# Second-level Strassen for the m6 product, with its right-hand operands staged in DRAM and streamed back through the e6 slots

A Trainium2 kernel in Tile, reviewed for correctness before it was run.

## The reference

~~~python
import numpy as np
def setup_inputs():
    m, k, n = 4096, 4096, 4096
    return {
        "a": np.random.randn(m, k).astype(np.float32),
        "b": np.random.randn(k, n).astype(np.float32),
        "bias": np.random.randn(n).astype(np.float32),
    }
def reference(a: np.ndarray, b: np.ndarray, bias: np.ndarray) -> np.ndarray:
    return np.tanh(np.matmul(a, b) + bias)
import numpy as _np_drawn
_drawn = setup_inputs
def setup_inputs():
    _np_drawn.random.seed(43460892)
    return _drawn()
~~~

## The kernel before

This version passed the check below.

~~~python
from contextlib import ExitStack
import concourse.bass as bass
import concourse.tile as tile
from concourse import mybir
from concourse._compat import with_exitstack
from concourse.bass import ds
P = 128
QP = 32
NB = 512
NCW = 2 * NB
T = 16
TB = 4
TP = T // 2
PLAIN = 3
WARM = 8
fp32 = mybir.dt.float32
fp16 = mybir.dt.float16
bf16 = mybir.dt.bfloat16
ADD = mybir.AluOpType.add
SUB = mybir.AluOpType.subtract
MUL = mybir.AluOpType.mult
TANH = mybir.ActivationFunctionType.Tanh
COPY = mybir.ActivationFunctionType.Copy
PRODUCTS = {
    0: ("m2", "s2", "b11"),
    2: ("m5", "s5", "b22"),
    4: ("m3", "a11", "d3"),
    5: ("m1", "s1", "d1"),
    6: ("m4", "a22", "d4"),
    8: ("m6", "s6", "e6"),
    10: ("m7", "s7", "e7"),
}
SLOTS = 7
LEAD = 3
FIRST = {0: 6, 2: 0, 4: 4, 5: 5, 6: 2, 8: 8, 10: 10}
LAST = (ds(0, 384), ds(384, 128))
TWICE = {1: ("m3", "m4"), 2: ("m3", "m4"), 3: ("m3", "m4")}
TWO = {"m3": ("a11", "d3", "c", 0), "m4": ("a22", "d4", "d", 1)}
PLACE = {
    "m3": {"s2": 0, "s5": 1, "s1": 2, "s6": 3, "s7": 0},
    "m4": {"s2": 1, "s5": 2, "s1": 0, "s6": 3, "s7": 1},
}
OVER = {"e6": (0, 1), "e7": (1, 0)}
HALF = (ds(0, NB // 2), ds(NB // 2, NB // 2))
QUADS = ("a11", "a12", "a21", "a22")
ORDER = "ABCCBAABCCBAABCCBAABCCBA"
ROWS = {"A": (0, 1), "B": (2, 3), "C": (4, 5)}
CTILES = (("e7_2", "e6_2"), ("e7_3", "e6_3"))
@with_exitstack
def kernel_body(
    ctx: ExitStack,
    tc: tile.TileContext,
    a: bass.AP,
    b: bass.AP,
    bias: bass.AP,
    out: bass.AP,
):
    nc = tc.nc
    M, K = a.shape
    K2, N = b.shape
    assert (M, K, K2, N) == (4096, 4096, 4096, 4096)
    NC = N // NCW
    NP = M // (2 * P)
    KQ = K // 4
    singles = ctx.enter_context(tc.tile_pool(name="singles", bufs=1))
    bops = ctx.enter_context(tc.tile_pool(name="bops", bufs=1))
    quads = ctx.enter_context(tc.tile_pool(name="quads", bufs=2))
    sums = ctx.enter_context(tc.tile_pool(name="sums", bufs=3))
    wide = ctx.enter_context(tc.tile_pool(name="wide", bufs=8))
    temps = ctx.enter_context(tc.tile_pool(name="temps", bufs=2))
    outs = ctx.enter_context(tc.tile_pool(name="outs", bufs=3))
    psum = ctx.enter_context(tc.tile_pool(name="psum", bufs=1, space=bass.MemoryType.PSUM))
    dram = ctx.enter_context(tc.tile_pool(name="dram", bufs=1, space=bass.MemoryType.DRAM))
    ctx.enter_context(tc.manual_schedule())
    def tt(out_, in0, in1, op):
        nc.vector.tensor_tensor(out=out_, in0=in0, in1=in1, op=op)
    zeros = singles.tile([P, NB], fp16, name="zeros")
    ident = singles.tile([P, P], fp16, name="ident")
    scratch = [dram.tile([P, 4, T, P], fp16, name=f"scratch_{i}") for i in range(NP)]
    def bank(n, s, what):
        two = items[n][2] is not None
        if what == "w":
            return banks[5 + 2 * (n % 2)]
        if what == "z":
            return banks[4 + 2 * (n % 2) + (s if two else 0)]
        return banks[(0 if what == "d" else 2) + (s if two else n % 2)]
    items = []
    for c in range(NC):
        order = list(range(NP)) if c % 2 == 0 else list(range(NP - 1, -1, -1))
        duo = tuple(order[:2])
        if c > 0:
            items += [(c, duo, 0, True), (c, duo, 1, True)]
        items += [(c, (i,), None, False) for i in order[2 if c else PLAIN:-2]]
        duo = tuple(reversed(order[-2:]))
        if c < NC - 1:
            items += [(c, duo, 0, False), (c, duo, 1, False)]
        else:
            items += [(c, (i,), None, False) for i in order[-2:]]
    early = {*range(5, NP)}
    partner, twos = {}, {}
    for c in TWICE:
        alone = [
            n for n, item in enumerate(items)
            if item[0] == c and item[2] is None and (c > 1 or item[1][0] in early)
        ]
        alone = alone[: len(alone) // 2 * 2]
        partner.update(zip(alone[::2], alone[1::2]))
        twos.update({n: [i for i in TWICE[c] if i == "m3" or n > alone[1]] for n in alone})
    second = {v: k for k, v in partner.items()}
    def by_two(n, what):
        return what in twos.get(n, ())
    def again(n):
        return items[n][3]
    def stays(n):
        return n + 2 < len(items) and items[n + 2][3]
    def natural(n):
        c, pairs, part, _ = items[n]
        return not again(n) and (c == 0 or (c == 1 and pairs[0] not in early))
    def kept(n):
        c, pairs, part, _ = items[n]
        return natural(n) and (c == 1 or pairs[0] in early)
    nat, aset = {}, {}
    def load_nat(n, r):
        c, pairs, part, _ = items[n]
        for u in range(2):
            if n < LEAD:
                tl = wide.tile([P, 4, KQ // 2], fp16, name="nat", tag="wide")
                for q in (0, 2, 1, 3):
                    src = a[ds((2 * pairs[0] + r) * P, P), ds(q * KQ + u * KQ // 2, KQ // 2)]
                    nc.gpsimd.dma_start(
                        out=tl[ds(q * QP, QP), :, :],
                        in_=src.rearrange("(mb p) k -> p mb k", p=QP),
                    )
            elif part is None:
                tl = wide.tile([P, 2, KQ], fp16, name="nat", tag="wide")
                for q in (0, 2, 1, 3):
                    src = a[ds((2 * pairs[0] + r) * P + u * 2 * QP, 2 * QP), ds(q * KQ, KQ)]
                    nc.gpsimd.dma_start(
                        out=tl[ds(q * QP, QP), :, :],
                        in_=src.rearrange("(mb p) k -> p mb k", p=QP),
                    )
            else:
                tl = wide.tile([P, 4, KQ // 2], fp16, name="nat", tag="wide")
                for q in (0, 2, 1, 3):
                    src = a[ds((2 * pairs[u] + r) * P, P), ds(q * KQ + part * KQ // 2, KQ // 2)]
                    nc.gpsimd.dma_start(
                        out=tl[ds(q * QP, QP), :, :],
                        in_=src.rearrange("(mb p) k -> p mb k", p=QP),
                    )
            nat[n, r, u] = tl
    def quad(n, name):
        if name not in aset[n]:
            aset[n][name] = quads.tile([P, T, P], fp16, name=name, tag=name)
        return aset[n][name]
    def transpose(dst, src, lowest):
        nb, tb = src.shape[2], src.shape[3] // QP
        split = [(0, nb, "P mb b (t x) -> P mb b t x")]
        if lowest:
            split = [(0, 1, "P mb b (x t) -> P mb b t x"), (1, nb - 1, split[0][2])]
        for b0, n, order in split:
            if n:
                nc.vector.transpose(
                    dst[:, ds(b0 * tb, n * tb), :].rearrange(
                        "P (b t) (mb p) -> P mb b t p", t=tb, p=QP
                    ),
                    src[:, :, ds(b0, n), :].rearrange(order, t=tb),
                )
    def turn(n, name, u):
        c, pairs, part, _ = items[n]
        r, h = int(name[1]) - 1, int(name[2]) - 1
        src = nat[n, r, u].rearrange("P mb (b h k) -> P mb b h k", h=2, k=TB * QP)[:, :, :, h, :]
        if part is None and n >= LEAD:
            dst = quad(n, name)[:, :, ds(u * 2 * QP, 2 * QP)]
        else:
            dst = quad(n, name)[:, ds(u * TP, TP), :]
        transpose(dst, src, h == 0 and not part and not (u and n < LEAD))
    def stored(n, name):
        c, pairs, part, _ = items[n]
        i = QUADS.index(name)
        if part is None:
            return [(quad(n, name), scratch[pairs[0]][:, i, :, :])]
        return [
            (quad(n, name)[:, ds(s * TP, TP), :], scratch[p][:, i, ds(part * TP, TP), :])
            for s, p in enumerate(pairs)
        ]
    def keep(n, name):
        if kept(n):
            for here, there in stored(n, name):
                nc.sync.dma_start(out=there, in_=here)
    def fetch(n, name):
        for here, there in stored(n, name):
            nc.sync.dma_start(out=here, in_=there)
    def asum(n, name, half=None):
        s = aset[n]
        x, y = {
            "s2": ("a21", "a22"), "s5": ("a12", "a11"), "s1": ("a22", "a11"),
            "s6": ("a21", "a11"), "s7": ("a22", "a12"),
        }[name]
        over = {"s6": "a21", "s7": "a12"}.get(name)
        if half == 1:
            pass
        elif over is None or stays(n):
            s[name] = sums.tile([P, T, P], fp16, name=name, tag="sum")
        else:
            s[name] = s[over]
        ts_ = ds(0, T) if half is None else ds(half * TP, TP)
        tt(s[name][:, ts_], s[x][:, ts_], s[y][:, ts_], SUB)
    bop, raw = {}, {}
    side = bops.tile([P, TB, NCW], fp16, name="side", tag="side")
    def new_bop(name, blk):
        if blk == 0 and name in ("b11", "e6"):
            bop[name, blk] = side[:, :, ds(0 if name == "b11" else NB, NB)]
        else:
            bop[name, blk] = bops.tile([P, TB, NB], fp16, name=f"{name}_{blk}", tag=f"{name}_{blk}")
        return bop[name, blk]
    def load_b(dst, c, blk, h, j, nt=TB):
        off = b.offset + (2 * blk + h) * TB * QP * N + c * NCW + j * NB
        dx, dt = (1, QP) if h or blk else (TB, 1)
        for t in range(0, TB, nt):
            for q in (0, 2, 1, 3):
                src = bass.AP(
                    tensor=b.tensor, offset=off + (q * KQ + t * dt) * N,
                    ap=[[dx * N, QP], [dt * N, nt], [1, NB]],
                )
                nc.gpsimd.dma_start(out=dst[ds(q * QP, QP), ds(t, nt)], in_=src)
    def load_raw(name, c, blk):
        raw[name, blk] = wide.tile([P, TB, NB], fp16, name=name, tag="wide")
        nt = TB // 2 if c == 2 and name == "b21" else TB
        load_b(raw[name, blk], c, blk, *((0, 1) if name == "b12" else (1, 0)), nt)
    def load_op(name, c, blk):
        load_b(new_bop(name, blk), c, blk, *((0, 0) if name == "b11" else (1, 1)))
    def bsum(name, blk):
        x, y, op = {
            "d3": ("b12", "b22", ADD), "d1": ("b11", "b22", SUB), "d4": ("b11", "b21", ADD),
            "e6": ("b11", "b12", ADD), "e7": ("b21", "b22", ADD),
        }[name]
        x, y = (bop[i, blk] if (i, blk) in bop else raw[i, blk] for i in (x, y))
        tt(new_bop(name, blk), x, y, op)
    bias_bc = singles.tile([P, NCW], fp32, name="bias_bc")
    def load_bias(c):
        nb = NB if c == NC - 1 else NCW
        for n0 in range(0, NCW, nb):
            src = bias[ds(c * NCW + n0, nb)]
            nc.sync.dma_start(
                out=bias_bc[:, ds(n0, nb)],
                in_=bass.AP(tensor=src.tensor, offset=src.offset, ap=[[0, P], *src.ap]),
            )
    def bias_parts():
        x = bops.tile([2 * QP, 2, NB], fp32, name="x", tag="d1_1")
        parts = bops.tile([2 * QP, 3, NB], bf16, name="parts", tag="d4_1")
        pick = bops.tile([2 * QP, 2, P], bf16, name="pick", tag="e6_1")
        nc.vector.memset(zeros, 0.0)
        nc.vector.memset(ident, 1.0)
        nc.vector.memset(x[:, 0], 0.0)
        nc.sync.dma_start(out=x[::QP, 0], in_=bias[:NCW].rearrange("(j n) -> j n", n=NB))
        nc.vector.memset(pick, 0.0)
        for j in range(2):
            nc.vector.memset(pick[ds(j * QP, 1), j], 1.0)
        return x, parts, pick
    def split_bias(i, x, parts, pick):
        if i == 0:
            nc.vector.tensor_scalar(
                out=parts[:, 0], in0=x[:, 0], scalar1=3e38, scalar2=-3e38,
                op0=mybir.AluOpType.min, op1=mybir.AluOpType.max,
            )
            tt(x[:, 1], x[:, 0], parts[:, 0], SUB)
        else:
            nc.vector.tensor_copy(parts[:, 1], x[:, 1])
            tt(parts[:, 2], x[:, 1], parts[:, 1], SUB)
    def spread_bias(x, parts, pick):
        ps = [psum.tile([P, NB], fp32, name="spread", tag=f"ps_{4 + j}") for j in range(2)]
        for i in range(3):
            for j in range(2):
                nc.tensor.matmul(ps[j], pick[:, j], parts[:, i], start=i == 0, stop=i == 2)
        for j in range(2):
            nc.scalar.copy(bias_bc[:, ds(j * NB, NB)], ps[j])
    state, asides = {}, {}
    def last_product(n, left, right):
        c, (pair,), part, _ = items[n]
        st = state[n, 0]
        for to, half, queue in ((st["v"], LAST[0], nc.sync), (st["w"], LAST[1], nc.scalar)):
            for t in range(T):
                nc.tensor.matmul(
                    to[:, half], aset[n][left][:, t, :], bop[right, t // TB][:, t % TB, half],
                    start=False, stop=t == T - 1, skip_group_check=True,
                )
            o = new_out()
            nc.scalar.activation(o[:, half], to[:, half], TANH)
            queue.dma_start(
                out=out[ds((2 * pair + 1) * P, P), ds(c * NCW + NB + half.start, half.size)],
                in_=o[:, half],
            )
    def product(n, what, left, right):
        c, pairs, part, _ = items[n]
        for s, pair in enumerate(pairs):
            st = state.setdefault((n, s), {})
            where = {"m2": "z", "m5": "z", "m1": "z", "m7": "z", "m3": "c", "m4": "d", "m6": "v"}[what]
            if n < LEAD:
                where = {"m1": "w", "m7": "w"}.get(what, where)
            st[where] = bank(n, s, where)
            ts_ = range(T) if part is None else range(TP)
            for i, t in enumerate(ts_):
                at = aset[n][left][:, t + s * TP, :]
                tb = t if part is None else part * TP + t
                bt = bop[right, tb // TB][:, tb % TB, :]
                nc.tensor.matmul(
                    st[where], at, bt,
                    start=(what == "m2" or n < LEAD and what == "m1") and i == 0, stop=i == len(ts_) - 1,
                    skip_group_check=True,
                )
            if n < LEAD:
                lead_after(n, what, st)
            else:
                after(n, s, what, st)
    def store(o, pair, r, c, j):
        nc.sync.dma_start(
            out=out[ds((2 * pair + r) * P, P), ds(c * NCW + j * NB, NB)], in_=o
        )
    def new_out():
        return outs.tile([P, NB], fp32, name="o", tag="o")
    def result(src, *where):
        o = new_out()
        nc.scalar.activation(o, src, TANH)
        store(o, *where)
    def after(n, s, what, st):
        c, pairs, part, _ = items[n]
        pair = pairs[s]
        first, last = part in (None, 0), part in (None, 1)
        if what == "m2":
            add21 = bias_bc[:, :NB] if first else asides[pair][0]
            add12 = bias_bc[:, NB:] if first else asides[pair][1]
            st["d"] = bank(n, s, "d")
            if by_two(n, "m4"):
                st["ds"] = temps.tile([P, NB], fp32, name="ds", tag="ds")
                tt(st["ds"], st["z"], add21, ADD)
            else:
                tt(st["d"], st["z"], add21, ADD)
            st["s"] = temps.tile([P, NB], fp32, name="s", tag="sc")
            tt(st["s"], st["z"], add12, SUB)
        elif what == "m5":
            st["c"] = bank(n, s, "c")
            if by_two(n, "m3"):
                tt(st["s"], st["z"], st["s"], SUB)
                if n in second:
                    twice_after(n, "m3")
            else:
                tt(st["c"], st["z"], st["s"], SUB)
        elif what == "m3":
            if last:
                st["cs"] = temps.tile([P, NB], fp32, name="cs", tag="sc")
                nc.scalar.copy(st["cs"], st["c"])
                if not first:
                    tt(st["cs"], st["cs"], asides[pair][2], ADD)
                result(st["c"], pair, 0, c, 1)
            else:
                asides[pair] = [
                    tl[:, i]
                    for tl in (wide.tile([P, 2, NB], fp32, name="aside", tag="wide") for _ in range(2))
                    for i in range(2)
                ]
                nc.scalar.copy(asides[pair][1], st["c"])
        elif what == "m1":
            if last:
                st["v"] = bank(n, s, "v")
                if n in partner:
                    twice(n, "m3", 2)
                if n < len(items) - 1:
                    tt(st["v"], st["cs"], st["z"], SUB)
                else:
                    st["w"] = bank(n - 1, s, "z")
                    for to, half in ((st["v"], LAST[0]), (st["w"], LAST[1])):
                        tt(to[:, half], st["cs"][:, half], st["z"][:, half], SUB)
            else:
                st["v"] = bank(n, s, "v")
                nc.scalar.activation(st["v"], st["z"], COPY, scale=-1.0)
        elif what == "m4":
            if last:
                st["ds"] = temps.tile([P, NB], fp32, name="ds", tag="ds")
                nc.scalar.copy(st["ds"], st["d"])
                if not first:
                    tt(st["ds"], st["ds"], asides[pair][3], ADD)
                result(st["d"], pair, 1, c, 0)
            else:
                nc.scalar.copy(asides[pair][0], st["d"])
        elif what == "m6":
            if last:
                result(st["v"], pair, 1, c, 1)
            else:
                nc.scalar.copy(asides[pair][2], st["v"])
        else:
            if last:
                if n in twos and n + 2 < len(items) and not again(n + 2) and not natural(n + 2):
                    fetch(n + 2, "a12")
                o = new_out()
                tt(o, st["ds"], st["z"], SUB)
                nc.scalar.activation(o, o, TANH)
                store(o, pair, 0, c, 0)
            else:
                nc.scalar.activation(asides[pair][3], st["z"], COPY, scale=-1.0)
    lefts, rights, away = [], {}, {}
    def new_right(what, *names):
        for name in names:
            rights[what, name] = wide.tile([P, TP, NB // 2], fp16, name="g", tag="wide")
    def new_lefts():
        lefts[:] = [
            tl[:, ds(i * TP, TP)]
            for tl in (wide.tile([P, T, P], fp16, name="h", tag="wide") for _ in range(2))
            for i in range(2)
        ]
    def quarter(what, r, j, i):
        return bop[TWO[what][1], 2 * r + i][:, :, HALF[j]]
    def twice_right(what, name):
        x, y, op = {
            "d1": ((0, 0), (1, 1), SUB), "d4": ((0, 0), (1, 0), ADD), "d3": ((0, 1), (1, 1), ADD),
            "e6": ((0, 0), (0, 1), ADD), "e7": ((1, 0), (1, 1), ADD),
        }[name]
        over = OVER.get(name)
        for i in range(2):
            if (what, name) in rights:
                to = rights[what, name][:, ds(i * TB, TB)]
            else:
                to = quarter(what, *over, i)
            tt(to, quarter(what, *x, i), quarter(what, *y, i), op)
    def move(what, c, out_):
        for name, (r, j) in OVER.items():
            if out_:
                away[what, c, name] = dram.tile([P, TP, NB // 2], fp16, name=f"away_{what}_{c}_{name}")
            for i in range(2):
                there = away[what, c, name][:, ds(i * TB, TB)]
                here = quarter(what, r, j, i)
                nc.sync.dma_start(*(there, here) if out_ else (here, there))
    def twice_left(n, what, name):
        left = TWO[what][0]
        p, q = ([aset[i][left][:, ds(h * TP, TP)] for h in range(2)] for i in (n, partner[n]))
        x, y = {
            "s2": (q[0], q[1]), "s5": (p[1], p[0]), "s1": (q[1], p[0]),
            "s6": (q[0], p[0]), "s7": (p[1], q[1]),
        }[name]
        tt(lefts[PLACE[what][name]], x, y, SUB)
    def twice_clear(n, what):
        where = TWO[what][2]
        for i, j in ((n, 1), (partner[n], 0)):
            nc.scalar.copy(bank(i, 0, where)[:, HALF[j]], zeros[:, HALF[0]])
    def twice(n, what, group):
        left_, right_, where, wh = TWO[what]
        p, q = bank(n, 0, where), bank(partner[n], 0, where)
        w = banks[5 + 2 * (n % 2)][:, HALF[wh]]
        def one(to, left, right):
            over = OVER.get(right, right)
            for t in range(TP):
                if isinstance(left, str):
                    at = lefts[PLACE[what][left]][:, t]
                else:
                    at = aset[left[0]][left_][:, left[1] * TP + t]
                if (what, right) in rights:
                    bt = rights[what, right][:, t]
                else:
                    bt = quarter(what, *over, t // TB)[:, t % TB]
                nc.tensor.matmul(
                    to, at, bt, start=False, stop=t == TP - 1, skip_group_check=True
                )
        if group == 0:
            one(q[:, HALF[0]], "s2", (0, 0))
            one(p[:, HALF[1]], "s5", (1, 1))
            x = new_out()[:, HALF[0]]
            nc.scalar.copy(x, q[:, HALF[0]])
            tt(w, x, p[:, HALF[1]], ADD)
        elif group == 1:
            one(w, "s1", "d1")
            one(q[:, HALF[0]], (partner[n], 1), "d4")
            one(p[:, HALF[1]], (n, 0), "d3")
            x = new_out()[:, HALF[0]]
            nc.scalar.copy(x, w)
            tt(p[:, HALF[0]], q[:, HALF[0]], x, SUB)
            tt(q[:, HALF[1]], p[:, HALF[1]], x, SUB)
        if group in (2, 3):
            one(p[:, HALF[0]], "s7", "e7")
        if group in (2, 4):
            one(q[:, HALF[1]], "s6", "e6")
        if group in (2, 3):
            twice_after(n, what)
        if group in (2, 4) and what == "m4":
            twice_after(partner[n], what)
    def twice_after(n, what):
        c, (pair,), part, _ = items[n]
        st = state[n, 0]
        if what == "m3":
            st["cs"] = temps.tile([P, NB], fp32, name="cs", tag="sc")
            tt(st["cs"], st["c"], st["s"], ADD)
            result(st["cs"], pair, 0, c, 1)
        else:
            tt(st["ds"], st["ds"], st["d"], ADD)
            result(st["ds"], pair, 1, c, 0)
    def lead_bias(n):
        nc.scalar.copy(bank(n, 0, "d"), bias_bc[:, :NB])
    def set_aside(st):
        st["zs"] = temps.tile([P, NB], fp32, name="zs", tag="sc")
        nc.scalar.copy(st["zs"], st["z"])
    def lead_add(n):
        c, (pair,), part, _ = items[n]
        st = state[n, 0]
        if n == 0:
            set_aside(st)
        tt(st["d"], st["d"], st["zs"], ADD)
        st["ds"] = temps.tile([P, NB], fp32, name="ds", tag="ds")
        nc.scalar.copy(st["ds"], st["d"])
    def lead_after(n, what, st):
        c, (pair,), part, _ = items[n]
        if what == "m2":
            st["c"] = bank(n, 0, "c")
            tt(st["c"], bias_bc[:, NB:], st["z"], SUB)
            if n:
                set_aside(st)
        elif what == "m3":
            st["cs"] = temps.tile([P, NB], fp32, name="cs", tag="sc")
            nc.scalar.copy(st["cs"], st["c"])
            result(st["d"], pair, 1, c, 0)
        elif what == "m1":
            st["v"] = st["c"]
            tt(st["v"], st["cs"], st["w"], SUB)
        elif what == "m5":
            o = new_out()
            tt(o, st["cs"], st["z"], ADD)
            nc.scalar.activation(o, o, TANH)
            store(o, pair, 0, c, 1)
            tt(st["ds"], st["ds"], st["z"], SUB)
        elif what == "m6":
            result(st["v"], pair, 1, c, 1)
        elif what == "m7":
            o = new_out()
            tt(o, st["ds"], st["w"], SUB)
            nc.scalar.activation(o, o, TANH)
            store(o, pair, 0, c, 0)
    work = {}
    def at_slot(slot, f, *args):
        work.setdefault(slot, []).append((f, args))
    def prepare(n):
        s0 = SLOTS * (n - 1)
        part = items[n][2]
        if again(n):
            at_slot(s0, lambda: aset[n].update((i, aset[n - 2][i]) for i in QUADS))
        elif natural(n):
            loads = {0: (-5, -4), 1: (4, 5), 2: (6, 7)}.get(n, (s0 - 7, s0 - 4))
            for r in (1, 0):
                at_slot(loads[1 - r], load_nat, n, r)
                if n == 1 and r:
                    at_slot(loads[0], store_ends, "A")
            turns = {
                0: (("a22", (-2, -1)), ("a21", (-2, -1)), ("a11", (3, 3)), ("a12", (3, 4))),
                1: (("a22", (5, 6)), ("a21", (5, 6)), ("a11", (8, 9)), ("a12", (8, 9))),
                2: (("a22", (10, 10)), ("a21", (12, 12)), ("a11", (14, 14)), ("a12", (15, 15))),
                3: (("a22", (15, 15)), ("a21", (17, 17)), ("a11", (18, 18)), ("a12", (19, 19))),
            }.get(n, [(i, (s0 + x, s0 + y)) for i, (x, y) in {
                "a22": (0, 0), "a21": (2, 2), "a11": (3, 4), "a12": (5, 5)
            }.items()])
            for name, at in turns:
                at_slot(at[0], turn, n, name, 0)
            for name, at in turns:
                at_slot(at[1], turn, n, name, 1)
                if n == 0 and name == "a22":
                    at_slot(-1, asum, n, "s2", 0)
                if n:
                    at_slot(at[1], keep, n, name)
        else:
            behind = n - 2 in partner
            for name, at in (
                ("a22", 1 if behind and by_two(n - 2, "m4") else 0), ("a21", 1),
                ("a11", -1 if n in second else 0 if behind else 2), ("a12", 4),
            ):
                if name != "a12" or n - 2 not in twos:
                    at_slot(s0 + at, fetch, n, name)
        late = stays(n)
        end_ = n == len(items) - 1
        sums_at = {"s2": 4, "s5": 6, "s1": 9}
        sums_at["s6"] = 12 if late else 13 if end_ else 8
        sums_at["s7"] = 15 if late else 12 if end_ else 13
        if n == 0:
            at_slot(-1, asum, n, "s2", 1)
            sums_at = {"s1": 10, "s5": 11, "s6": 12, "s7": 13}
        elif n == 1:
            sums_at = {"s2": 6, "s1": 9, "s5": 9, "s6": 13, "s7": 15}
        elif n == 2:
            sums_at = {"s2": 6, "s1": 8, "s5": 9, "s6": 12, "s7": 13}
        elif n == 3:
            sums_at["s2"] = 3
        elif n - 2 in partner and by_two(n - 2, "m4"):
            sums_at["s2"] = 3
        if n - 2 in twos and n not in twos and part is None:
            sums_at["s5"] = 8
        for name, at in sums_at.items():
            at_slot(s0 + at, asum, n, name)
        if n < LEAD:
            at_slot(s0 + 11, lead_add, n)
            if n:
                at_slot(s0 + 4, lead_bias, n)
    def change(c, part, n):
        s0 = SLOTS * n
        blks = (2 * part, 2 * part + 1)
        for i, blk in enumerate(blks):
            at_slot(s0 + 1, load_op, "b11", c, blk)
            at_slot(s0 + 3, load_op, "b22", c, blk)
            at_slot(s0 + (4 if part else -3), load_raw, "b12", c, blk)
            at_slot(s0 + (8 if part else -2), load_raw, "b21", c, blk)
            s1 = s0 + 2 * part + i
            at_slot(s1 + 8, bsum, "d3", blk)
            at_slot(s1 + 9, bsum, "e6", blk)
            at_slot(s1 + 11, bsum, "d1", blk)
            at_slot(s1 + 12, bsum, "d4", blk)
            at_slot(s1 + 13, bsum, "e7", blk)
    mb = {}
    def opening_b(i, *js):
        for j in js or (0, 1):
            name = f"b{i % 2 + 1}{j + 1}"
            if i % 2 == j:
                load_op(name, 0, i // 2)
            else:
                load_raw(name, 0, i // 2)
    def right(kt, j):
        i, t = divmod(kt, TB)
        name = f"b{i % 2 + 1}{j + 1}"
        return (bop if i % 2 == j else raw)[name, i // 2][:, t, :]
    def down(m, j, k0, k1, fresh=False, stop=False):
        for kt in range(k0, k1):
            nc.tensor.matmul(
                mb[m % 4, j], aq[m, kt // T][:, kt % T, :], right(kt, j),
                start=fresh and kt == k0, stop=stop and kt == k1 - 1, skip_group_check=True,
            )
    aq = {}
    for h in range(2):
        for m in range(4):
            aq[m, h] = quads.tile([P, T, P], fp16, name=f"o{QUADS[m]}", tag=QUADS[m])
        for m in ROWS["C"]:
            aq[m, h] = bops.tile([P, T, P], fp16, name="ao", tag=CTILES[h][m - 4])
    rest = [(temps, "sc"), (temps, "ds"), (outs, "o"), (temps, "sc"), (temps, "ds"), (outs, "o"), (outs, "o")]
    taken = [0]
    def narrow(name):
        pool, tag = rest[taken[0] % len(rest)]
        taken[0] += 1
        return pool.tile([P, NB], fp32, name=name, tag=tag)
    spill = {}
    def put_aside(m, j):
        spill[m, j] = narrow("spill")
        nc.scalar.copy(spill[m, j], mb[m % 4, j])
    def bring_back(m, j):
        nc.scalar.copy(mb[m % 4, j], spill.pop((m, j)))
    def add_bias(m, aside):
        for j in range(2):
            to = spill[m, j] if aside else mb[m, j]
            tt(to, to, bias_bc[:, ds(j * NB, NB)], ADD)
    landed = {}
    def land(key, m, k0, nk, nrow=2):
        tl = sums.tile([P, 4 * nrow, nk * QP], fp16, name="land", tag="sum")
        for q in (0, 2, 1, 3):
            src = a[ds(m * P, nrow * P), ds(q * KQ + k0 * QP, nk * QP)]
            nc.gpsimd.dma_start(
                out=tl[ds(q * QP, QP)], in_=src.rearrange("(mb p) k -> p mb k", p=QP)
            )
        landed[key] = (tl, m, k0, nk)
    def turn_in(key, rows, k0=None, nk=None):
        tl, m0, l0, ln = landed[key]
        k0, nk = (l0, ln) if k0 is None else (k0, nk)
        for m in rows:
            src = tl[:, ds(4 * (m - m0), 4), ds((k0 - l0) * QP, nk * QP)]
            transpose(
                aq[m, k0 // T][:, ds(k0 % T, nk), :],
                src.rearrange("P mb (b k) -> P mb b k", k=min(nk, TB) * QP), k0 == 0,
            )
    def fill(n, w):
        ps = psum.tile([P, NB], fp32, name="warm", tag="ps_3")
        for i in range(n):
            nc.tensor.matmul(
                ps[:, ds(0, w)], zeros[:, :P], zeros[:, :w], start=i == 0, stop=i == n - 1
            )
    first = sums.tile([P, 4, 4, TB * QP], fp16, name="first", tag="sum")
    coarse = [bops.tile([P, 4, TB * QP], fp32, name="coarse", tag=t) for t in ("d3_1", "d3_2")]
    def load_first(m, queue, out_):
        src = a[ds(m * P, P), :].rearrange("p (q k) -> p q k", q=4)[:, :, ds(0, TB * QP)]
        queue.dma_start(out=out_, in_=src)
    load_first(0, nc.sync, coarse[0])
    load_first(1, nc.scalar, coarse[1])
    bias_tiles = bias_parts()
    fill(WARM, NB)
    load_first(2, nc.gpsimd, first[:, 2])
    nc.gpsimd.affine_select(
        out=ident, in_=ident, compare_op=mybir.AluOpType.is_equal, fill=0.0,
        base=0, pattern=[[-1, P]], channel_multiplier=1,
    )
    load_first(3, nc.gpsimd, first[:, 3])
    new_bop("b11", 0)
    raw["b12", 0] = side[:, :, ds(NB, NB)]
    for t in range(0, TB, 2):
        for q in (0, 2, 1, 3):
            src = bass.AP(
                tensor=b.tensor, offset=b.offset + (q * KQ + t) * N,
                ap=[[TB * N, QP], [N, 2], [1, NCW]],
            )
            nc.gpsimd.dma_start(out=side[ds(q * QP, QP), ds(t, 2), :], in_=src)
    land("C0", 4, 0, TP)
    opening_b(1)
    land("B1", 2, TB, TP)
    def turn_first(m, copy):
        if m < 2:
            copy(first[:, m], coarse[m])
        if m == 0:
            split_bias(0, *bias_tiles)
        tp = psum.tile([P, TB, P], fp16, name="tp", tag=f"ps_{4 + m}")
        for t in range(TB):
            nc.tensor.transpose(tp[:, t, :], first[:, m, :].rearrange("P q (x t) -> P t (q x)", t=TB)[:, t], ident)
        for t in range(0, TB, 2):
            copy(aq[m, 0][:, ds(t, 2), :], tp[:, ds(t, 2), :])
    turn_first(0, nc.vector.tensor_copy)
    fill(1, NB)
    turn_first(1, nc.scalar.copy)
    fill(3, NB)
    split_bias(1, *bias_tiles)
    turn_first(2, nc.vector.tensor_copy)
    fill(1, NB)
    turn_first(3, nc.scalar.copy)
    spread_bias(*bias_tiles)
    fill(2, NB)
    land("A1", 0, TB, TP)
    opening_b(2)
    for m in range(4):
        for j in range(2):
            mb[m, j] = psum.tile([P, NB], fp32, name=f"ps_{2 * m + j}", tag=f"ps_{2 * m + j}")
    banks = [mb[i] for i in ((3, 0), (0, 0), (2, 1), (1, 0), (2, 0), (0, 1), (3, 1), (1, 1))]
    ends = {}
    def end(m, j):
        if m in ROWS["C"]:
            if m not in ends:
                ends[m] = wide.tile([P, 2, NB], fp32, name="ends", tag="wide")
            o = ends[m][:, j]
        else:
            ends[m, j] = o = narrow("o") if m in ROWS["B"] or (m, j) == (0, 1) else new_out()
        nc.scalar.activation(o, mb[m % 4, j], TANH)
    def store_ends(g):
        for j in range(2):
            for m in reversed(ROWS[g]):
                nc.gpsimd.dma_start(
                    out=out[ds(m * P, P), ds(j * NB, NB)],
                    in_=ends[m][:, j] if g == "C" else ends[m, j],
                )
    def visit(v):
        g = ORDER[v]
        i = ORDER[:v].count(g)
        rows = ROWS[g]
        across = [(m, j) for j in range(2) for m in rows]
        if v == 0:
            for m in range(4):
                for j in range(2):
                    down(m, j, 0, 2, True)
        if i == 0 and g in "AB":
            for m, j in across:
                down(m, j, 2, TB, stop=True)
                if g == "A":
                    put_aside(m, j)
            return
        leaves = g != "B" and g != ORDER[v + 1]
        if i == 7:
            across = [(m, j) for j in range(2) for m in reversed(rows)]
        for m, j in across if v > 4 else [(m, j) for m in rows for j in range(2)]:
            down(m, j, TB * i, TB * (i + 1), i == 0, leaves or i == 7)
            if i == 7:
                end(m, j)
                if (m, j) == (3, 0):
                    lead_bias(0)
                if g == "B":
                    bring_back(*next(iter(spill)))
            elif leaves:
                put_aside(m, j)
            other = m + 4 if g == "A" else m - 4
            if leaves and i < 7 and (other, j) in spill:
                bring_back(other, j)
    def last_visit(j):
        for m in ROWS["A"]:
            down(m, j, 7 * TB, 8 * TB, stop=True)
            end(m, j)
    for slot, f, *args in (
        (-22, turn_in, "C0", (4, 5)),
        (-21, add_bias, 2, False), (-21, add_bias, 3, False),
        (-20, add_bias, 0, True), (-20, add_bias, 1, True),
        (-20, land, "C2", 4, TP, TP), (-20, opening_b, 3),
        (-19, turn_in, "B1", (2,), TB, 2), (-19, turn_in, "B1", (2,), TB + 2, 2),
        (-19, turn_in, "B1", (3,), TB, TB),
        (-18, turn_in, "A1", (0,), TB, 2), (-18, turn_in, "A1", (0,), TB + 2, 2),
        (-18, turn_in, "A1", (1,), TB, TB), (-18, turn_in, "A1", (0, 1), TP, TB),
        (-17, turn_in, "B1", (2, 3), TP, TB),
        (-17, land, "B3", 2, 3 * TB, TP), (-17, land, "A3", 0, 3 * TB, TP), (-17, opening_b, 4),
        (-17, add_bias, 4, True), (-17, add_bias, 5, True), (-17, bsum, "d4", 0),
        (-16, turn_in, "C2", (4, 5)),
        (-15, land, "C4", 4, T, TP), (-15, opening_b, 5),
        (-15, bsum, "d3", 0), (-15, bsum, "e6", 0), (-14, bsum, "d1", 0), (-14, bsum, "e7", 0),
        (-13, turn_in, "B3", (2, 3), 3 * TB, TB), (-13, turn_in, "B3", (2, 3), T, TB),
        (-13, turn_in, "A3", (0, 1), 3 * TB, TB), (-13, turn_in, "A3", (0, 1), T, TB),
        (-12, land, "B5", 2, 5 * TB, TP), (-12, land, "A5", 0, 5 * TB, TP), (-12, opening_b, 6),
        (-12, bsum, "d4", 1), (-12, bsum, "d3", 1), (-11, bsum, "e6", 1), (-11, bsum, "d1", 1),
        (-10, turn_in, "C4", (4, 5)), (-10, bsum, "e7", 1),
        (-9, land, "C6", 4, 6 * TB, TP), (-9, opening_b, 7),
        (-9, bsum, "d4", 2), (-8, bsum, "d3", 2), (-8, bsum, "e6", 2),
        (-7, turn_in, "B5", (2, 3)), (-7, turn_in, "A5", (0, 1)),
        (-6, land, "AB7", 0, 7 * TB, TB, 4),
        (-6, bsum, "d1", 2), (-6, bsum, "e7", 2),
        (-4, turn_in, "C6", (4, 5)),
        (-3, bsum, "d4", 3), (-3, bsum, "d3", 3), (-3, bsum, "d1", 3),
        (-2, turn_in, "AB7", (2, 3)),
        (0, turn_in, "AB7", (0, 1)), (0, bsum, "e6", 3), (1, bsum, "e7", 3),
        (0, store_ends, "B"), (7, store_ends, "C"),
    ):
        at_slot(slot, f, *args)
    for n in range(len(items)):
        aset[n] = {}
        prepare(n)
    for c in range(1, NC):
        n = next(n for n in range(len(items)) if items[n][0] == c)
        change(c, 0, n - 2)
        change(c, 1, n - 1)
        at_slot(SLOTS * (n - 1) + 3, load_bias, c)
    for c in TWICE:
        s0 = SLOTS * next(n for n in range(len(items)) if items[n][0] == c)
        at_slot(s0 + 10, rights.clear)
        at_slot(s0 + 10, new_right, "m3", "d1", "d4", "d3")
        for i, name in enumerate(("d1", "d4", "d3", "e6", "e7")):
            at_slot(s0 + 10 + i, twice_right, "m3", name)
        at_slot(s0 + 10, new_right, "m4", "d1")
        at_slot(s0 + 14, new_right, "m4", "d4", "d3")
        for at, name in ((15, "d1"), (16, "d4"), (17, "d3"), (28, "e6"), (29, "e7")):
            at_slot(s0 + at, twice_right, "m4", name)
        at_slot(s0 + 14, new_lefts)
        if c < NC - 1:
            s1 = SLOTS * max(n for n in partner if items[n][0] == c)
            for what, there, back in (("m3", 6, 13 if c == 1 else 6), ("m4", 10, 14)):
                at_slot(s0 + there, move, what, c, True)
                at_slot(s1 + back, move, what, c, False)
    groups = {}
    for n in partner:
        s0 = SLOTS * n
        for name, at in (("s2", 1), ("s5", 1), ("s1", 2), ("s6", 3), ("s7", 4)):
            at_slot(s0 + at, twice_left, n, "m3", name)
        at_slot(s0 + 2, twice_clear, n, "m3")
        groups[s0 + 2] = (n, "m3", 0)
        groups[s0 + 4] = (n, "m3", 1)
        if by_two(n, "m4"):
            for name, at in (("s2", 4), ("s5", 5), ("s1", 6), ("s6", 6), ("s7", 7)):
                at_slot(s0 + at, twice_left, n, "m4", name)
            at_slot(s0 + 5, twice_clear, n, "m4")
            groups[s0 + 6] = (n, "m4", 0)
            groups[s0 + 7] = (n, "m4", 1)
            if partner[n] == len(items) - 1:
                groups[s0 + 8] = (n, "m4", 3)
                groups[s0 + 13] = (n, "m4", 4)
            else:
                groups[s0 + 8] = (n, "m4", 2)
    for slot in range(1 - len(ORDER), SLOTS * len(items) + 4):
        for f, args in work.get(slot, ()):
            f(*args)
        if slot < 0:
            visit(slot + len(ORDER) - 1)
        elif slot == 3:
            last_visit(0)
            last_visit(1)
        for pos, p in PRODUCTS.items():
            n, r = divmod(slot - pos, SLOTS)
            if r == 0 and 0 <= n < len(items):
                if n < LEAD:
                    product(n, *PRODUCTS[FIRST[pos]])
                elif p[0] in ("m3", "m4") and by_two(n, p[0]):
                    pass
                elif n < len(items) - 1 or p[0] not in ("m6", "m7"):
                    product(n, *p)
                elif p[0] == "m6":
                    product(n, *PRODUCTS[10])
                else:
                    last_product(n, *PRODUCTS[8][1:])
        if slot in groups:
            twice(*groups[slot])
_INS = ['a', 'b', 'bias']
_OUTS = [((4096, 4096), 'float32')]
def kernel(**inputs):
    import numpy as _np
    import concourse.bacc as _bacc
    import concourse.tile as _tile
    from concourse import mybir as _mybir
    from concourse.bass_utils import run_bass_kernel_spmd as _run
    nc = _bacc.Bacc("TRN2", target_bir_lowering=False, num_devices=1)
    arrays, args = {}, []
    for name in _INS:
        a = _np.ascontiguousarray(inputs[name])
        if a.dtype.kind in "iu":
            a = a.astype(_np.int64)
        arrays[f"in_{name}_dram"] = a
        args.append(nc.dram_tensor(f"in_{name}_dram", a.shape, _mybir.dt.from_np(a.dtype), kind="ExternalInput").ap())
    for i, (shape, dtype) in enumerate(_OUTS):
        dt = _mybir.dt.from_np(_np.dtype(dtype))
        args.append(nc.dram_tensor(f"out_{i}_dram", shape, dt, kind="ExternalOutput").ap())
    with _tile.TileContext(nc) as tc:
        kernel_body(tc, *args)
    r = _run(nc, [arrays], core_ids=[0])
    got = tuple(r.results[0][f"out_{i}_dram"] for i in range(len(_OUTS)))
    return got[0]
~~~

## The change

The kernel already splits m3 and m4 of paired row blocks by a second Strassen step, and this version does the same for m6 in most pairs of chunks 1 to 3. SBUF has no room for seven more right-hand operands, so they are computed once per chunk, written to DRAM with the plain e6 blocks, and pulled back in order of use through the three slots `e6_1` to `e6_3`. The first partner's s6 goes into the idle e6 half of `side`, and the products accumulate in PSUM banks 5 and 7. The e6 blocks are restored after the last streamed pair, and the schedule before a two-part item is tightened.

~~~diff
--- before.py
+++ after.py
@@ -34,12 +34,15 @@
 LEAD = 3
 FIRST = {0: 6, 2: 0, 4: 4, 5: 5, 6: 2, 8: 8, 10: 10}
 LAST = (ds(0, 384), ds(384, 128))
 TWICE = {1: ("m3", "m4"), 2: ("m3", "m4"), 3: ("m3", "m4")}
-TWO = {"m3": ("a11", "d3", "c", 0), "m4": ("a22", "d4", "d", 1)}
+TWO = {"m3": ("a11", "d3", "c", 0), "m4": ("a22", "d4", "d", 1), "m6": ("s6", "e6", "w", None)}
+STREAMED = (1, 2, 3)
+STREAM = ((1, 1), (0, 0), "d3", "d4", "d1", "e7", "e6")
 PLACE = {
     "m3": {"s2": 0, "s5": 1, "s1": 2, "s6": 3, "s7": 0},
     "m4": {"s2": 1, "s5": 2, "s1": 0, "s6": 3, "s7": 1},
+    "m6": {"s2": 0, "s5": 2, "s1": 1, "s6": 3, "s7": 2},
 }
 OVER = {"e6": (0, 1), "e7": (1, 0)}
 HALF = (ds(0, NB // 2), ds(NB // 2, NB // 2))
 QUADS = ("a11", "a12", "a21", "a22")
@@ -96,20 +99,27 @@
             items += [(c, duo, 0, False), (c, duo, 1, False)]
         else:
             items += [(c, (i,), None, False) for i in order[-2:]]
     early = {*range(5, NP)}
-    partner, twos = {}, {}
+    partner, twos, streams = {}, {}, {}
     for c in TWICE:
         alone = [
             n for n, item in enumerate(items)
             if item[0] == c and item[2] is None and (c > 1 or item[1][0] in early)
         ]
         alone = alone[: len(alone) // 2 * 2]
         partner.update(zip(alone[::2], alone[1::2]))
         twos.update({n: [i for i in TWICE[c] if i == "m3" or n > alone[1]] for n in alone})
+        if c in STREAMED:
+            streams[c] = alone[2 : -2 if c == NC - 1 else None : 2]
+            for n in streams[c]:
+                twos[n].append("m6")
+                twos[n + 1].append("m6")
     second = {v: k for k, v in partner.items()}
     def by_two(n, what):
         return what in twos.get(n, ())
+    def alters(n):
+        return by_two(n, "m6") and items[n + 2][2] is not None
     def again(n):
         return items[n][3]
     def stays(n):
         return n + 2 < len(items) and items[n + 2][3]
@@ -189,8 +199,10 @@
                 nc.sync.dma_start(out=there, in_=here)
     def fetch(n, name):
         for here, there in stored(n, name):
             nc.sync.dma_start(out=here, in_=there)
+    def by_four(x):
+        return x if len(x.shape) == 4 else x.rearrange("p (a b) m -> p a b m", b=TB)
     def asum(n, name, half=None):
         s = aset[n]
         x, y = {
             "s2": ("a21", "a22"), "s5": ("a12", "a11"), "s1": ("a22", "a11"),
@@ -198,8 +210,12 @@
         }[name]
         over = {"s6": "a21", "s7": "a12"}.get(name)
         if half == 1:
             pass
+        elif name == "s6" and n in partner and by_two(n, "m6"):
+            s[name] = side[:, :, ds(NB, NB)].rearrange("p a (b m) -> p a b m", m=P)
+            tt(s[name], by_four(s[x]), by_four(s[y]), SUB)
+            return
         elif over is None or stays(n):
             s[name] = sums.tile([P, T, P], fp16, name=name, tag="sum")
         else:
             s[name] = s[over]
@@ -430,46 +446,59 @@
                 here = quarter(what, r, j, i)
                 nc.sync.dma_start(*(there, here) if out_ else (here, there))
     def twice_left(n, what, name):
         left = TWO[what][0]
-        p, q = ([aset[i][left][:, ds(h * TP, TP)] for h in range(2)] for i in (n, partner[n]))
+        p, q = (
+            [by_four(aset[i][left])[:, ds(h * TP // TB, TP // TB)] for h in range(2)]
+            for i in (n, partner[n])
+        )
         x, y = {
             "s2": (q[0], q[1]), "s5": (p[1], p[0]), "s1": (q[1], p[0]),
             "s6": (q[0], p[0]), "s7": (p[1], q[1]),
         }[name]
-        tt(lefts[PLACE[what][name]], x, y, SUB)
+        tt(by_four(lefts[PLACE[what][name]]), x, y, SUB)
     def twice_clear(n, what):
         where = TWO[what][2]
         for i, j in ((n, 1), (partner[n], 0)):
             nc.scalar.copy(bank(i, 0, where)[:, HALF[j]], zeros[:, HALF[0]])
     def twice(n, what, group):
         left_, right_, where, wh = TWO[what]
         p, q = bank(n, 0, where), bank(partner[n], 0, where)
-        w = banks[5 + 2 * (n % 2)][:, HALF[wh]]
+        w = q[:, HALF[1]] if wh is None else banks[5 + 2 * (n % 2)][:, HALF[wh]]
         def one(to, left, right):
             over = OVER.get(right, right)
             for t in range(TP):
                 if isinstance(left, str):
                     at = lefts[PLACE[what][left]][:, t]
                 else:
-                    at = aset[left[0]][left_][:, left[1] * TP + t]
+                    at = by_four(aset[left[0]][left_])[:, left[1] * TP // TB + t // TB, t % TB]
                 if (what, right) in rights:
                     bt = rights[what, right][:, t]
                 else:
                     bt = quarter(what, *over, t // TB)[:, t % TB]
                 nc.tensor.matmul(
                     to, at, bt, start=False, stop=t == TP - 1, skip_group_check=True
                 )
-        if group == 0:
+            if what == "m6":
+                pull()
+        if group == 0 and what == "m6":
+            one(p[:, HALF[1]], "s5", (1, 1))
+            one(q[:, HALF[0]], "s2", (0, 0))
+        elif group == 0:
             one(q[:, HALF[0]], "s2", (0, 0))
             one(p[:, HALF[1]], "s5", (1, 1))
+        if group == 0:
             x = new_out()[:, HALF[0]]
             nc.scalar.copy(x, q[:, HALF[0]])
             tt(w, x, p[:, HALF[1]], ADD)
+        elif group == 5:
+            one(p[:, HALF[1]], (n, 0), "d3")
+            one(q[:, HALF[0]], (partner[n], 1), "d4")
         elif group == 1:
             one(w, "s1", "d1")
-            one(q[:, HALF[0]], (partner[n], 1), "d4")
-            one(p[:, HALF[1]], (n, 0), "d3")
+            if what != "m6":
+                one(q[:, HALF[0]], (partner[n], 1), "d4")
+                one(p[:, HALF[1]], (n, 0), "d3")
             x = new_out()[:, HALF[0]]
             nc.scalar.copy(x, w)
             tt(p[:, HALF[0]], q[:, HALF[0]], x, SUB)
             tt(q[:, HALF[1]], p[:, HALF[1]], x, SUB)
@@ -478,20 +507,55 @@
         if group in (2, 4):
             one(q[:, HALF[1]], "s6", "e6")
         if group in (2, 3):
             twice_after(n, what)
-        if group in (2, 4) and what == "m4":
+        if group in (2, 4) and what != "m3":
             twice_after(partner[n], what)
     def twice_after(n, what):
         c, (pair,), part, _ = items[n]
         st = state[n, 0]
         if what == "m3":
             st["cs"] = temps.tile([P, NB], fp32, name="cs", tag="sc")
             tt(st["cs"], st["c"], st["s"], ADD)
             result(st["cs"], pair, 0, c, 1)
+        elif what == "m6":
+            o = new_out()
+            nc.scalar.copy(o, st["v"])
+            tt(o, o, bank(n, 0, "w"), ADD)
+            nc.scalar.activation(o, o, TANH)
+            store(o, pair, 1, c, 1)
         else:
             tt(st["ds"], st["ds"], st["d"], ADD)
             result(st["ds"], pair, 1, c, 0)
+    forms, blocks, queue, pulled = {}, {}, [], [0]
+    def put_form(c, name):
+        forms[c, name] = dram.tile([P, TP, NB // 2], fp16, name=f"form_{c}_{STREAM.index(name)}")
+        for i in range(2):
+            here = ds(i * TB, TB)
+            if isinstance(name, tuple):
+                nc.gpsimd.dma_start(out=forms[c, name][:, here], in_=quarter("m6", *name, i))
+        if not isinstance(name, tuple):
+            stage = rights["m6", name] = rights["m4", ("d1", "d4", "d3")[STREAM.index(name) % 3]]
+            twice_right("m6", name)
+            nc.gpsimd.dma_start(out=forms[c, name], in_=stage)
+            del rights["m6", name]
+    def put_block(c, blk):
+        blocks[c, blk] = dram.tile([P, TB, NB], fp16, name=f"block_{c}_{blk}")
+        nc.gpsimd.dma_start(out=blocks[c, blk], in_=bop["e6", blk])
+    def begin(c):
+        queue.extend((c, name) for n in streams[c] for name in STREAM)
+        for i in range(3):
+            pull()
+    def pull():
+        if queue:
+            c, name = queue.pop(0)
+            pulled[0] += 1
+            rights["m6", name] = bops.tile(
+                [P, TP, NB // 2], fp16, name="form", tag=f"e6_{1 + pulled[0] % 3}"
+            )
+            nc.gpsimd.dma_start(out=rights["m6", name], in_=forms[c, name])
+    def bring_block(c, blk):
+        nc.gpsimd.dma_start(out=new_bop("e6", blk), in_=blocks[c, blk])
     def lead_bias(n):
         nc.scalar.copy(bank(n, 0, "d"), bias_bc[:, :NB])
     def set_aside(st):
         st["zs"] = temps.tile([P, NB], fp32, name="zs", tag="sc")
@@ -586,8 +650,12 @@
         elif n - 2 in partner and by_two(n - 2, "m4"):
             sums_at["s2"] = 3
         if n - 2 in twos and n not in twos and part is None:
             sums_at["s5"] = 8
+        if n in second and alters(second[n]):
+            sums_at["s7"] = 11
+        if by_two(n, "m6"):
+            sums_at["s6"] = 10 if n in partner else 5
         for name, at in sums_at.items():
             at_slot(s0 + at, asum, n, name)
         if n < LEAD:
             at_slot(s0 + 11, lead_add, n)
@@ -822,9 +890,18 @@
         for i, name in enumerate(("d1", "d4", "d3", "e6", "e7")):
             at_slot(s0 + 10 + i, twice_right, "m3", name)
         at_slot(s0 + 10, new_right, "m4", "d1")
         at_slot(s0 + 14, new_right, "m4", "d4", "d3")
-        for at, name in ((15, "d1"), (16, "d4"), (17, "d3"), (28, "e6"), (29, "e7")):
+        later = 0
+        if c in STREAMED:
+            later = 8
+            for at, name in zip((15, 15, 15, 16, 17, 19, 20), STREAM):
+                at_slot(s0 + at, put_form, c, name)
+            for blk in range(4):
+                at_slot(s0 + 21, put_block, c, blk)
+                at_slot(SLOTS * streams[c][-1] + 15, bring_block, c, blk)
+            at_slot(s0 + 30, begin, c)
+        for at, name in ((15 + later, "d1"), (16 + later, "d4"), (17 + later, "d3"), (28, "e6"), (29, "e7")):
             at_slot(s0 + at, twice_right, "m4", name)
         at_slot(s0 + 14, new_lefts)
         if c < NC - 1:
             s1 = SLOTS * max(n for n in partner if items[n][0] == c)
@@ -836,21 +913,30 @@
         s0 = SLOTS * n
         for name, at in (("s2", 1), ("s5", 1), ("s1", 2), ("s6", 3), ("s7", 4)):
             at_slot(s0 + at, twice_left, n, "m3", name)
         at_slot(s0 + 2, twice_clear, n, "m3")
-        groups[s0 + 2] = (n, "m3", 0)
-        groups[s0 + 4] = (n, "m3", 1)
+        groups.setdefault(s0 + 2, []).append((n, "m3", 0))
+        groups.setdefault(s0 + 4, []).append((n, "m3", 1))
+        if by_two(n, "m6"):
+            for name, at in (("s5", 7), ("s2", 8), ("s1", 10), ("s6", 10), ("s7", 10)):
+                at_slot(s0 + at, twice_left, n, "m6", name)
+            at_slot(s0 + 8, twice_clear, n, "m6")
+            groups[s0 + 9] = [(n, "m6", 0)]
+            groups[s0 + 10] = [(n, "m6", 5)]
+            groups[s0 + 12] = [(n, "m6", 1)]
+            groups[s0 + (13 if alters(n) else 14)] = [(n, "m6", 2)]
         if by_two(n, "m4"):
             for name, at in (("s2", 4), ("s5", 5), ("s1", 6), ("s6", 6), ("s7", 7)):
                 at_slot(s0 + at, twice_left, n, "m4", name)
             at_slot(s0 + 5, twice_clear, n, "m4")
-            groups[s0 + 6] = (n, "m4", 0)
-            groups[s0 + 7] = (n, "m4", 1)
+            groups[s0 + 6] = [(n, "m4", 0)]
+            groups[s0 + 7] = [(n, "m4", 1)]
             if partner[n] == len(items) - 1:
-                groups[s0 + 8] = (n, "m4", 3)
-                groups[s0 + 13] = (n, "m4", 4)
-            else:
-                groups[s0 + 8] = (n, "m4", 2)
+                groups[s0 + 8] = [(n, "m4", 3)]
+                groups[s0 + 13] = [(n, "m4", 4)]
+            else:
+                at = 9 if by_two(n, "m6") else 8
+                groups.setdefault(s0 + at, []).append((n, "m4", 2))
     for slot in range(1 - len(ORDER), SLOTS * len(items) + 4):
         for f, args in work.get(slot, ()):
             f(*args)
         if slot < 0:
@@ -859,21 +945,25 @@
             last_visit(0)
             last_visit(1)
         for pos, p in PRODUCTS.items():
             n, r = divmod(slot - pos, SLOTS)
+            if p[0] == "m7" and alters(second.get((slot - 6) // SLOTS)):
+                n, r = divmod(slot - 6, SLOTS)
+            elif p[0] == "m7" and r == 0 and alters(second.get(n)):
+                continue
             if r == 0 and 0 <= n < len(items):
                 if n < LEAD:
                     product(n, *PRODUCTS[FIRST[pos]])
-                elif p[0] in ("m3", "m4") and by_two(n, p[0]):
+                elif p[0] in ("m3", "m4", "m6") and by_two(n, p[0]):
                     pass
                 elif n < len(items) - 1 or p[0] not in ("m6", "m7"):
                     product(n, *p)
                 elif p[0] == "m6":
                     product(n, *PRODUCTS[10])
                 else:
                     last_product(n, *PRODUCTS[8][1:])
-        if slot in groups:
-            twice(*groups[slot])
+        for group in groups.get(slot, ()):
+            twice(*group)
 _INS = ['a', 'b', 'bias']
 _OUTS = [((4096, 4096), 'float32')]
 def kernel(**inputs):
     import numpy as _np
~~~

## The check

The check is the build for the chip, then a run in the instruction-level simulator with its race detector on. The run must end, and the outputs must be finite and agree with the reference within bounds. The ways it can end:

A. it passes
B. a data race: two accesses to the same memory (SBUF, PSUM or DRAM) that nothing orders, a PSUM bank conflict among them
C. a semaphore race: a wait that different increments can meet, or an increment or clear that is not ordered with a wait and can change what the wait sees
D. deadlock or hang: instructions wait on each other for ever, whether the build finds the cycle, the simulator stops, or the run times out
E. NaN or inf turns up in an output or on the way
F. wrong values: finite, but they differ from the reference by more than the check allows
G. a read of memory that was never written or still holds another tile's data, or an access out of bounds
H. the build refuses the kernel: no space, an operand or instruction that the hardware rules do not allow, or a check of the builder such as low-precision accumulation
I. the chip stops the program with an error

## The review, before the run

The items number 61. The streamed pairs start at n = 17, 19, 21 (chunk 1), 33 to 41 (chunk 2) and 49 to 57 (chunk 3), all odd. Below, +k means slot 7n+k of the first partner and S is the chunk's first slot.

**e6 blocks and forms.** The e6 sums finish by S+5. `put_form` runs at S+15 to S+20 and `put_block` at S+21. The last plain m6 before streaming is at S+29, and `begin` at S+30 takes the three slots. `bring_block` is at +15 of the last pair, after its last group at +13 or +14. The next plain m6 is 169 against 162, 309 against 302, and 421 against 414. No read of a displaced block was found.

**Stream order.** The `one` calls run (1,1), (0,0), d3, d4, d1, e7, e6, exactly `STREAM`. Three pulls at `begin` plus one per `one` keep the tag `1 + pulled[0] % 3` equal to that of the form just consumed. Queue length 7 per pair matches 7 calls. A name recurs only after 7 forms, so `rights` is not overwritten early.

**Staging.** d3, d4, d1, e7, e6 borrow the m4 tiles d3, d1, d4, d3, d1. The m4 forms are delayed to S+23..25 and first used at S+35; the in-place e6 of m4 stays at S+28. Tile orders each reuse after the DMA that reads it.

**s6 in `side`.** It is written at +3; the first is at S+31, after the last e6 block 0 read at S+29. It is last read at +10 and rewritten at +17. The partner's s6 overwrites a21 at +5, after s2 read it at +4. Its last read is at +10, and the next a21 load comes at +15.

**lefts.** m6 s5 takes place 2 at +7 (m4 s5 used at +6). s2 takes 0 at +8 (m4 s1 used at +7). s1, s6, s7 take 1, 3, 2 at +10, after m4 group 2 and m6 group 0 at +9. The next m3 writes at +15.

**PSUM.** p is bank 7 and q is bank 5. m3 uses bank 7 half 0 until +4 and m4 half 1 until +7; m6 clears at +8 and ends at +14. Bits in both banks are set, since earlier `start` matmuls covered all 512 columns, so zero-then-accumulate holds. `w = q[:, HALF[1]]` is copied to x before it is overwritten. v (banks 3 and 2) is untouched until +16.

**The two-part item after 41/42.** n = 43 starts bank 7 at slot 301 and writes c in both banks 2 and 3 at 303. `alters` moves m6 group 2 to 300. m7 of 42 runs at 300, after m1 at 299, s7 at 298 and m4 group 2 at 296. It is skipped at 304, so it runs once.

**Slots.** The wide pool is tightest at slot 161: two lefts, four nat tiles of n = 24 and two of n = 25, exactly 8 of 8. At 299 there are four raw tiles and two lefts. outs and temps hold nothing across slots that they did not before. Every slot wait looks back in code order, so no cycle appears.

**Shapes and rules.** The by_four views agree at [P,2,4,128] and [P,4,4,128], three free dimensions, which fits the 3-D operands the Trainium skill gives for tensor_tensor in "DVE: scalar operands, raw-bit mode, write accounting and state across instructions". Each DVE instruction has at most one PSUM input. A form is 4096 bytes per partition, equal to an e6 block. DMAs are fp16 to fp16.

**Outputs.** Each (1,1) block of a streamed pair is stored once, by `twice_after`; plain m6 is skipped.

**Numerics.** The (1,1) block now carries two-level error from both m3 and m6. A rough variance count in units of one rounding gives 36 before and 60 after, about 1.3 times the rms in that quarter. Pre-activations have a standard deviation near 64, so tanh saturates almost everywhere.

The place deserving least trust is the exact fit of wide at slot 161, followed by the added fp16 error.

A 84%, B 2%, C 1%, D 4%, E 1%, F 4%, G 2%, H 2%, I 0%.

Forecast: A.

## The result

The version passed the check. It also gave the right result on a Trainium2 chip.

## An earlier try

An earlier version of this change gave wrong values:

~~~text
output 0 (4096, 4096): relative error 1.082e-01 (under 2e-2 is asked for); farthest at (3200, 2561): 1.0 for -1.0
~~~

From that version to this one:

~~~diff
--- before.py
+++ after.py
@@ -117,6 +117,8 @@
     second = {v: k for k, v in partner.items()}
     def by_two(n, what):
         return what in twos.get(n, ())
+    def alters(n):
+        return by_two(n, "m6") and items[n + 2][2] is not None
     def again(n):
         return items[n][3]
     def stays(n):
@@ -649,6 +651,8 @@
             sums_at["s2"] = 3
         if n - 2 in twos and n not in twos and part is None:
             sums_at["s5"] = 8
+        if n in second and alters(second[n]):
+            sums_at["s7"] = 11
         if by_two(n, "m6"):
             sums_at["s6"] = 10 if n in partner else 5
         for name, at in sums_at.items():
@@ -919,7 +923,7 @@
             groups[s0 + 9] = [(n, "m6", 0)]
             groups[s0 + 10] = [(n, "m6", 5)]
             groups[s0 + 12] = [(n, "m6", 1)]
-            groups[s0 + 14] = [(n, "m6", 2)]
+            groups[s0 + (13 if alters(n) else 14)] = [(n, "m6", 2)]
         if by_two(n, "m4"):
             for name, at in (("s2", 4), ("s5", 5), ("s1", 6), ("s6", 6), ("s7", 7)):
                 at_slot(s0 + at, twice_left, n, "m4", name)
@@ -942,6 +946,10 @@
             last_visit(1)
         for pos, p in PRODUCTS.items():
             n, r = divmod(slot - pos, SLOTS)
+            if p[0] == "m7" and alters(second.get((slot - 6) // SLOTS)):
+                n, r = divmod(slot - 6, SLOTS)
+            elif p[0] == "m7" and r == 0 and alters(second.get(n)):
+                continue
             if r == 0 and 0 <= n < len(items):
                 if n < LEAD:
                     product(n, *PRODUCTS[FIRST[pos]])
~~~

## Why

The earlier try shows a place that broke before. Its worst element is (3200, 2561). Row 3200 is 25 × 128, so r = 1 of pair 12. Column 2561 is 2 × 1024 + 512 + 1, so chunk 2, j = 1. Chunk 2's single items start at n = 31 with pair 2, so pair 12 is n = 41, the first partner of the last streamed pair of that chunk.

Its neighbour is n = 43, a two-part item. For n = 41 the m6 bank `p` comes from `return banks[5 + 2 * (n % 2)]`, which is bank 7. For n = 43, `banks[4 + 2 * (n % 2) + (s if two else 0)]` with s = 1 is bank 7 too. m2 of n = 43 runs at slot 301 with `start` on its first matmul and covers all 512 columns.

The earlier try ran m6 group 2 at 7 × 41 + 14 = 301. Within a slot, products are issued before groups, so m2 overwrote `p` before `twice_after` added it to `v`. The group then added s7·e7 into half of item 43's `z`, on which m5 goes on accumulating. Tile kept each access in code order, so no race appeared, only wrong numbers. A random sign in one block of the 256 would give about sqrt(2/256) = 0.088, if the relative error is a ratio of norms; the reported 0.108 fits damage to a second item as well.

`groups[s0 + (13 if alters(n) else 14)]` moves that group to 300, so the last read of bank 7 precedes m2. n = 41 is the only first partner affected: n = 21 and n = 57 are followed by single items, whose `z` is bank 6.

m7 of n = 42 also moves, to slot 300. It runs once. At 304, `(slot - 6) // SLOTS` is still 42, so the first branch gives remainder 4 and nothing runs; the `continue` is not reached for it. By the code, m7 at 304 uses bank 4, free until 308, and s7 at 300 would still precede its use. The group's move is therefore what repairs the values. The edits came together, and each alone was not run.

Other tight places:

- **Form slots.** In chunks 1 and 2 `begin` pulls three tiles into `e6_2`, `e6_3`, `e6_1`, and in chunk 3 into `e6_1`, `e6_2`, `e6_3`. Each m6 `one` ends with `pull()`, whose tag `e6_{1 + pulled[0] % 3}` is that of the form just consumed. A pull placed before the matmuls would claim a slot whose reader comes later in code order.
- **Order of forms.** m6 swaps s5 before s2 in group 0 and has its own group 5, so its calls follow `STREAM`. With m4's order, the pull after s2·(0, 0) would claim the slot of (1, 1) before that form's reader in code order.
- **`side`.** s6 of the first partner is written at +3 and last read at +10 by group 5. The next pair writes at +17, and `bring_block` restores block 0 at +15, after the last streamed pair.
- **`wide`.** At slot 161 one `lefts` tile, four nat tiles of n = 24 and two of n = 25 hold seven of the eight slots; the other `lefts` tile, of places 0 and 1, is last read by group 1 at 159. Six `rights` and two `lefts` tiles hold all eight earlier in the chunk. The loads precede m6 group 2 of that slot in code order, so a ninth tile would wait on a release from a reader behind it. This was not run.
- **PSUM bits.** Banks 5 and 7 last saw `start` from two-part items over whole rows, so the zeros from `twice_clear` and DVE seeds are accumulated on, as the Trainium skill's "PSUM — Partial Sum Buffer" states for set bits.

The evidence does not give the error of the passing run, so the margin left by the extra fp16 level in m6 is unknown. Only one drawn input is shown.

## On a chip

A simulator pass alone is no proof for the chip, and the Trainium skill's "PSUM — Partial Sum Buffer" says colliding accesses raise an error or return wrong data on hardware. The chip run gave the right result, which closes this for that run only.

## The review in hindsight

The forecast was right. The step that decided it is the paragraph on n = 43: "n = 43 starts bank 7 at slot 301" and "`alters` moves m6 group 2 to 300". It computed the bank from the parity and the two-part rule, placed both accesses in slots, and so closed exactly the conflict that gave the earlier try wrong values.

"It is skipped at 304, so it runs once" is also correct, though the review does not say that the first branch does the skipping, with the remainder 4, and not the `continue`.

The review left the wide pool at slot 161 as its least trusted place. Its count of eight there includes a `lefts` tile last read at 159, so by the code seven are live; the pool is full earlier in the chunk, with six `rights` and two `lefts` tiles. The numerics were closed only by a rough variance count, which no printed figure confirms or contradicts.

## What to carry to other kernels

When a schedule is stretched so that a PSUM bank stays live longer, compute for every kind of neighbouring item which bank it takes and in which slot, including the rare item whose mapping differs. A scheduler that follows code order will faithfully carry out an overwrite placed too early, so the result is wrong values and not a race report. When a wrong element is reported, translate its row and column back to the item, since here that led straight to the last pair before a two-part item.
